# A change to a kernel

A Trainium2 kernel in raw Bass. Each change is traced through the code before it is run; then its result is given, and at the end why.

## The inputs

From the reference program:

~~~python
D_MODEL = 1024
BATCH = 1
SEQ = 1024
DEPTH = 2
DEC_BATCH = 8
DEC_SEQ = 16
PAST_LEN = 1024
CHUNK = 64
Q_BLOCK = 128
N_EVEN = (DEPTH + 1) // 2
N_ODD = DEPTH // 2
DN_ALPHA = (2.0 * DEPTH) ** 0.25
DN_BETA = (8.0 * DEPTH) ** -0.25
LN_EPS = 1e-5
NORM_EPS = 1e-6
ROPE_THETA = 500000.0
MLA_HEADS = 8
MLA_Q_LORA = 256
MLA_KV_LORA = 256
MLA_NOPE = 64
MLA_ROPE = 32
MLA_V = 64
MLA_SCALE = (MLA_NOPE + MLA_ROPE) ** -0.5
RET_HEADS = 8
RET_DK = 64
RET_DV = 64
RET_THETA = 10000.0
GLA_HEADS = 4
GLA_DK = 64
GLA_DV = 128
GLA_LOW_RANK = 16
GLA_GATE_NORM = 16.0
SWA_HEADS = 8
SWA_KV_HEADS = 2
SWA_GROUP = SWA_HEADS // SWA_KV_HEADS
SWA_HD = 64
WINDOW = 128
WINDOW_CHUNKS = WINDOW // CHUNK
SWA_ROT = SWA_HD // 4
SWA_SCALE = SWA_HD ** -0.5
D_FF = 2816
CONV_W = 3
EVEN_SIZES = (MLA_Q_LORA, MLA_KV_LORA, MLA_ROPE, RET_HEADS * RET_DK, RET_HEADS * RET_DK, RET_HEADS * RET_DV, RET_HEADS * RET_DV)
IN_EVEN = sum(EVEN_SIZES)
IN_ODD = sum(ODD_SIZES)
~~~

The reference program's inputs, by name, type and shape:

~~~text
x_prompt: float32 [1, 1024, 1024]
x_sample: float32 [8, 16, 1024]
cache_mla_ckv: float32 [1, 8, 1024, 256]
cache_mla_kpe: float32 [1, 8, 1024, 32]
state_ret: float32 [1, 8, 8, 64, 64]
state_gla: float32 [1, 8, 4, 64, 128]
cache_swa_k: float32 [1, 8, 128, 2, 64]
cache_swa_v: float32 [1, 8, 128, 2, 64]
state_ffn_conv: float32 [2, 8, 2, 5632]
w_in_even: float32 [1, 1024, 2592]
mla_q_norm: float32 [1, 256]
mla_w_uq: float32 [1, 256, 768]
mla_kv_norm: float32 [1, 256]
mla_w_ukv: float32 [1, 256, 1024]
ret_norm: float32 [1, 512]
w_out_even: float32 [1, 1024, 1024]
w_in_odd: float32 [1, 1024, 2320]
gla_w_a2: float32 [1, 16, 256]
gla_b_a: float32 [1, 256]
gla_norm: float32 [1, 512]
swa_sinks: float32 [1, 8]
w_out_odd: float32 [1, 1024, 1024]
ffn_w_up: float32 [2, 1024, 5632]
ffn_conv_w: float32 [2, 3, 5632]
ffn_conv_b: float32 [2, 5632]
ffn_w_down: float32 [2, 2816, 1024]
ln_mix_g: float32 [2, 1024]
ln_mix_b: float32 [2, 1024]
ln_ffn_g: float32 [2, 1024]
ln_ffn_b: float32 [2, 1024]
~~~

## The kernel

This version passes the check below. Parts that the changes do not touch are left out, as marked.

~~~python
from contextlib import contextmanager
import numpy as np
import concourse.bass as bass
from concourse import mybir
F = mybir.dt.float32
R = mybir.dt.float32r
ACT = mybir.ActivationFunctionType
ALU = mybir.AluOpType
AX = mybir.AxisListType
P = 128
D = 1024
KD = D // P
SEQ = 1024
TP = SEQ // P
NT = TP + 1
TOK = NT * P
# ... lines 17 to 22 left out
NEG = -1e30
MLA_H, MLA_C, NOPE, ROPE = 8, 256, 64, 32
MLA_SCALE = (NOPE + ROPE) ** -0.5
HD = 64
# ... lines 27 to 31 left out
class Chain:
    def __init__(self, eng, sem):
        self.eng, self.sem, self.done, self.n, self.i, self.per = eng, sem, 0, 0, None, 0
    def __call__(self, ins):
        self.n += 1
        ins.then_inc(self.sem, 1)
        self.eng.wait_ge(self.sem, self.done + self.n + (0 if self.i is None else self.i * self.per))
    @contextmanager
    def loop(self, count, per):
# ... lines 41 to 44 left out
        assert self.n == per, (str(self.sem), "links in a turn:", self.n)
        self.done, self.n, self.i = self.done + count * per, 0, None
class Ctx:
    def __init__(self, nc, A):
        self.nc, self.A = nc, A
    def sb(self, name, shape, dt=F):
        return self.nc.alloc_sbuf_tensor(name, shape, dt)
    def sem(self, name):
        return self.nc.alloc_semaphore(name=name)
def one(ap, i):
    return ap[bass.ds(i, 1)].squeeze(0)
class Split:
    def __init__(self, c, name, n, width, src, ring=4):
# ... lines 58 to 61 left out
        self.ld = [c.sem(f"{name}_loaded{s}") for s in range(ring)]
        self.w_hi = c.sem(name + "_hi_done")
        self.w_split = [c.sem(f"{name}_split_{e}") for e in ("pool", "dve")]
    def load(self, sp, i=0):
# ... lines 66 to 68 left out
    def make_hi(self, act, i=0, ks=None):
        for k in ks or range(self.n):
            act.wait_ge(self.ld[k % self.ring], i * (self.n // self.ring) * 16 + (k // self.ring + 1) * 16)
            self.c.nc.scalar.activation(self.hi[:, k, :], self.raw[:, k % self.ring, :], ACT.Copy).then_inc(self.w_hi, 1)
    def free_slots(self, pool):
        for split in self.w_split:
            pool.sem_inc(split, self.ring // 2)
# ... lines 76 to 80 left out
    def wait(self, pe, k, i=0):
# ... lines 82 to 91 left out
        last = mm3(c.nc, out, (c.xTh[:, k, xs], c.xTl[:, k, xs]), (w.hi[:, k, cols], w.lo[:, k, cols]),
                   k == 0, k == KD - 1)
    return last
def phase_start(c):
    nc, A = c.nc, c.A
    ld, hi, ms = c.sem("start_loaded"), c.sem("start_hi"), c.sem("start_done")
# ... lines 98 to 101 left out
    with nc.Block() as block:
        @block.sync
        def _(sp):
            sp.dma_start(c.ident[:], A["ident"]).then_inc(ms, 16)
            sp.dma_start(c.masks[:], A["masks"]).then_inc(ms, 16)
# ... lines 107 to 109 left out
        def _(act):
            act.wait_ge(ld, 16)
            for k in range(KD):
                s = slice(k * TOK, (k + 1) * TOK)
                nc.scalar.activation(hif[:, s], rawf[:, s], ACT.Copy).then_inc(hi, 1)
# ... lines 115 to 120 left out
def phase_latents(c, M):
    nc, A, PS = c.nc, c.A, c.PS
# ... lines 123 to 128 left out
    prj, ev, tr, tev, kp = (c.sem("lat_" + s) for s in ("projected", "evacuated", "transposed", "latT_ready", "kpe_projected"))
    rs_in, rs_out, nd, ld, outs, dch, ach = (c.sem("lat_" + s) for s in
                                       ("squares", "rstd", "normed", "consts", "stored", "dve", "act"))
    with nc.Block() as block:
        @block.sync
        def _(sp):
# ... lines 135 to 141 left out
            sp.dma_start(A["o_kpe"], M.KT[64:96, :]).then_inc(outs, 16)
# ... lines 143 to 148 left out
        def _(pe):
            for t in range(NT):
                if t >= 2:
                    pe.wait_ge(ev, t - 1)
                project_tile(c, pe, w, t, PS[:, t % 2, :], slice(0, 512)).then_inc(prj, 1)
# ... lines 154 to 160 left out
            for t in range(NT):
# ... lines 162 to 165 left out
                last.then_inc(tr, 1)
        @block.scalar
        def _(act):
            w.make_hi(act)
            for t in range(NT):
                act.wait_ge(prj, t + 1)
# ... lines 172 to 176 left out
                nc.scalar.activation(lat[:, t, :], PS[:, t % 2, :], ACT.Copy).then_inc(ev, 1)
# ... lines 178 to 181 left out
            for t in range(NT):
                act.wait_ge(tr, t + 1)
                nc.scalar.activation(M.latT[:, :, t * P:(t + 1) * P],
                                     PS[:, 6 + t % 2, :].rearrange("p (q n) -> p q n", q=4), ACT.Copy).then_inc(tev, 1)
        @block.vector
        def _(dve):
            link = Chain(dve, dch)
# ... lines 189 to 199 left out
            for g in range(3):
                dve.wait_ge(kp, g + 1)
                xs = slice(g * GRP, (g + 1) * GRP)
                nc.vector.tensor_tensor(M.KT[64:96, xs], PS[64:96, 2 + g, 0:GRP], M.T[64:96, xs], ALU.mult)
                link(nc.vector.tensor_tensor(tmp[64:96, :], PS[96:128, 2 + g, 0:GRP], M.T[96:128, xs], ALU.mult))
                link(nc.vector.tensor_tensor(M.KT[64:96, xs], M.KT[64:96, xs], tmp[64:96, :], ALU.add))
            nc.vector.tensor_copy(M.ckv_s[:], lat[:, TP, 256:512]).then_inc(kp, 1)
def softmax_max(nc, dve, link, mx, nm, scores, scale):
    link(nc.vector.tensor_reduce(out=mx, in_=scores, axis=AX.X, op=ALU.max))
    return nc.vector.tensor_scalar(nm, mx, -scale, None, ALU.mult)
def phase_mla_prompt(c, M):
    nc, A, PS = c.nc, c.A, c.PS
    V = c.sb("mla_v", [P, TP, 512])
    QH = c.sb("mla_qT", [P, 2, TOK])
    KTb = c.sb("mla_kTb", [P, SEQ])
    KT = (M.KT, KTb)
    wq = c.sb("mla_wq", [P, 2, 2, P])
    wk = c.sb("mla_wk", [P, 2, 2, NOPE])
    wkT = c.sb("mla_wkT", [NOPE, 2, 256])
    tmp = c.sb("rope_tmp", [P, GRP])
    Pb = c.sb("mla_p", [P, 2, D])
# ... lines 221 to 232 stand in the diff
        return PS[:, 2 * (u % 2):2 * (u % 2) + 2, :].rearrange("p b n -> p (b n)")[:, 0:(u % TP + 1) * P]
    def bank(x, n):
        return BANKS[n] if x == 0 else 7
    with nc.Block() as block:
        @block.gpsimd
# ... lines 238 to 257 stand in the diff
                for s in range(2):
                    last = nc.tensor.matmul(PS[:, t % 2, :], M.latT[:, 2 + s, tok(t)], M.wuv[:, s, :], start=s == 0, stop=s == 1)
                last.then_inc(vp, 1)
            pe.wait_ge(vr, TP)
            with pe.Fori(0, MLA_H // 2) as r:
# ... lines 263 to 279 stand in the diff
                    last.then_inc(ap_, 1)
# ... lines 281 to 287 stand in the diff
                    n = (i + 1) * P
# ... lines 289 to 297 stand in the diff
                        pe.wait_ge(pta, TP * r + 4 * (u // TP) + u % TP - 3)
                def transposes(u):
                    pe.wait_ge(ex, U * r + u + 1)
                    if u:
                        evacuated(u - 1)
                    for b in range(u % TP + 1):
                        last = nc.tensor.transpose(PS[:, 4 + b // 4, tok(b % 4)], Pb[:, u % 2, tok(b)], c.ident[:])
                    last.then_inc(tr, 1)
                def values(u):
                    x, i = u // TP, u % TP
                    pe.wait_ge(ow, U * r + u + 1)
                    for b in range(i + 1):
# ... lines 310 to 316 stand in the diff
                scores(0)
                for u in range(U):
# ... lines 319 to 331 stand in the diff
                        values(u - 1)
                evacuated(U - 1)
                values(U - 1)
        @block.scalar
        def _(act):
            for t in range(TP):
                act.wait_ge(vp, t + 1)
                nc.scalar.activation(V[:, t, :], PS[:, t % 2, :], ACT.Copy).then_inc(vr, 1)
# ... lines 340 to 350 stand in the diff
                    nc.scalar.activation(M.qabs[:, :, bass.ds(2 * r + x, 1), :].squeeze(2),
                                         PS[:, 7 if x else 5, 0:256].rearrange("p (s n) -> p s n", s=2), ACT.Copy).then_inc(ar, 1)
                def softmax(u):
                    if u >= 2:
                        act.wait_ge(tr, U * r + u - 1)
                    act.wait_ge(nms, U * r + u + 1)
                    nc.scalar.activation(Pb[:, u % 2, 0:(u % TP + 1) * P], scored(u), ACT.Exp, bias=nm[:, u % 4:u % 4 + 1], scale=MLA_SCALE,
                                         accum_out=rs[:, u % 4:u % 4 + 1]).then_inc(ex, 1)
                for n in range(5):
                    chunk(0, n)
                absorbed(0)
                softmax(0)
                for u in range(U):
# ... lines 364 to 372 stand in the diff
                        nc.scalar.activation(PTs[:, u % 2, 4:i + 1, :], PS[:, 5, 0:(i - 3) * P].rearrange("p (b n) -> p b n", n=P),
                                             ACT.Copy).then_inc(pta, 1)
        @block.vector
        def _(dve):
            link = Chain(dve, dch)
            nc.vector.tensor_copy(KTb[64:96, :], M.KT[64:96, 0:SEQ]).then_inc(kcp, 1)
# ... lines 379 to 385 stand in the diff
                    link(nc.vector.tensor_tensor(tmp[64:96, :], PS[96:128, bank(x, n), 0:GRP], M.T[96:128, xs], ALU.mult))
                    link(nc.vector.tensor_tensor(q, q, tmp[64:96, :], ALU.add))
                    dve.sem_inc(cd, 1)
                    if g == 2:
                        link(nc.vector.tensor_copy(M.qpe[64:96, bass.ds(2 * r + x, 1), :].squeeze(1), QH[64:96, x, TP * P:]))
                def largest(u):
                    dve.wait_ge(sc, U * r + u + 1)
                    link(softmax_max(nc, dve, link, mx[:, u % 4:u % 4 + 1], nm[:, u % 4:u % 4 + 1], scored(u), MLA_SCALE))
                    dve.sem_inc(nms, 1)
                def finish(u):
                    x, i = u // TP, u % TP
                    link(nc.vector.reciprocal(ri[:, u % 4:u % 4 + 1], rs[:, u % 4:u % 4 + 1]))
                    dve.wait_ge(pv, U * r + u + 1)
                    link(nc.vector.tensor_scalar(c.XM[:, i, bass.ds((2 * r + x) * 64, 64)], PS[:, 6, 0:64],
                                                 ri[:, u % 4:u % 4 + 1], None, ALU.mult))
                    dve.sem_inc(ow, 1)
                for n in range(3):
                    chunk(0, n)
                largest(0)
                for u in range(U):
                    if u + 1 < U:
                        largest(u + 1)
                    if u < 3:
                        chunk(1, u)
                    m = min(u % TP + 1, 4)
                    dve.wait_ge(tr, U * r + u + 1)
                    nc.vector.tensor_copy(PTs[:, u % 2, 0:m, :], PS[:, 4, 0:m * P].rearrange("p (b n) -> p b n", n=P)).then_inc(ptd, 1)
# ... lines 413 to 415 left out
def phase_mla_sample(c, M):
    nc, A, PS = c.nc, c.A, c.PS
    NK = PAST // P + 1
# ... lines 419 to 428 left out
    names = ("k_loaded", "k_loaded1", "own_loaded", "v_loaded", "q_ready", "scored", "max_ready", "exp_done", "transposed", "pT_ready", "pv_done", "o_ready",
             "o_transposed", "oT_ready", "uv_done", "dve")
    (kl0, kl1, ol_, vl, qd, sc, nms, ex, tr, pt, pv, orr, otr, otd, uv, dch) = (c.sem("ms_" + s) for s in names)
    rcd = c.sem("ms_reciprocal")
    kl = (kl0, kl1)
    scored = PS[:, 0:3, :].rearrange("p b n -> p (b n)")[:, 0:NK * P]
    def ge(eng, sem, v):
        if not isinstance(v, int) or v > 0:
            eng.wait_ge(sem, v)
    def slots(eng, step):
        step(0, 0, True, False, False)
        step(1, 1, True, True, False)
        with eng.Fori(0, NB // 2 - 2) as r:
# ... lines 442 to 447 left out
    with nc.Block() as block:
        @block.gpsimd
        def _(pool):
            for started in (otr, otd):
                pool.sem_inc(started, 1)
            pool.dma_start(ckv[:], A["c_ckv"][0]).then_inc(vl, 16)
            with pool.Fori(0, NB - 1) as b:
                pool.wait_ge(pv, b + 1)
                pool.dma_start(ckv[:], one(A["c_ckv"], b + 1)).then_inc(vl, 16)
        @block.sync
        def _(sp):
            sp.dma_start(M.KT[96:97, 0:NB * P], A["mla_own"]).then_inc(ol_, 16)
            def load(b, s):
                sp.dma_start(ckvT[:, s], one(A["c_ckvT"], b)).then_inc(kl[s], 16)
                sp.dma_start(kpeT[s][64:96, 0:PAST], one(A["c_kpeT"], b)).then_inc(kl[s], 16)
            load(0, 0)
            load(1, 1)
            with sp.Fori(0, NB // 2 - 1) as r:
                for s in range(2):
                    sp.wait_ge(sc, 2 * r + s + 1)
                    load(2 * r + 2 + s, s)
        @block.tensor
        def _(pe):
            def step(b, s, now, last1, last2):
                if now:
                    pe.wait_ge(kl[s], b * 16 + (32 - 16 * s))
                    pe.wait_ge(qd, b + 1)
                    ge(pe, ex, b)
                    for g in range(3):
                        n = P if g == 2 else 512
                        for q in range(2):
                            rhs = M.latT[:, 2 + q, TP * P:] if g == 2 else ckvT[:, s, q, g * 512:(g + 1) * 512]
                            nc.tensor.matmul(PS[:, g, 0:n], qb[:, s, q, :], rhs, start=q == 0, stop=False)
                        rhs = M.KT[64:97, TP * P:] if g == 2 else kpeT[s][64:96, g * 512:(g + 1) * 512]
                        last = nc.tensor.matmul(PS[:, g, 0:n], qpb[64:97 if g == 2 else 96, s, :], rhs, start=False, stop=True)
                    last.then_inc(sc, 1)
                if last2:
# ... lines 485 to 489 left out
                    last.then_inc(pv, 1)
                if last1:
                    pe.wait_ge(ex, b)
                    for k in range(NK):
                        last = nc.tensor.transpose(PS[:, 3 + k // 4, (k % 4) * P:(k % 4 + 1) * P], Pb[:, 1 - s, k * P:(k + 1) * P], c.ident[:])
                    last.then_inc(tr, 1)
# ... lines 496 to 509 left out
        def _(act):
            def step(b, s, now, last1, last2):
                if now:
                    act.wait_ge(nms, b + 1)
                    nc.scalar.activation(Pb[:, s, :], scored, ACT.Exp, bias=nm[:, s:s + 1], scale=MLA_SCALE, accum_out=rs[:, s:s + 1]).then_inc(ex, 1)
                if last1:
                    act.wait_ge(tr, b)
                    nc.scalar.activation(PTs[:, 1 - s, 4:NK, :], PS[:, 4:6, :].rearrange("p b n -> p (b n)")[:, 0:(NK - 4) * P]
                                         .rearrange("p (b n) -> p b n", n=P), ACT.Copy).then_inc(pt, 1)
# ... lines 519 to 526 left out
        def _(dve):
# ... lines 528 to 533 left out
            def step(b, s, now, last1, last2):
                if now:
                    dve.wait_ge(sc, b + 1)
                    nc.vector.tensor_reduce(out=mx[:, s:s + 1], in_=scored, axis=AX.X, op=ALU.max).then_inc(dch, 1)
                    dve.wait_ge(dch, b + 1)
                    nc.vector.tensor_scalar(nm[:, s:s + 1], mx[:, s:s + 1], -MLA_SCALE, None, ALU.mult).then_inc(nms, 1)
                    if not isinstance(b, int) or b + 1 < NB:
                        prepare(b + 1, 1 - s)
                if last2:
                    dve.wait_ge(pv, b - 1)
# ... lines 544 to 546 left out
                if last1:
                    dve.wait_ge(tr, b)
# ... lines 549 to 556 left out
def phase_linear(c, ret, G=None):
    nc, A, PS = c.nc, c.A, c.PS
# ... lines 559 to 570 left out
    S = c.sb(tag + "_state", [DK, 3, P])
# ... lines 572 to 591 left out
    (cl, prj, qkr, vgr, tr, qkT, sc, ptr, kv, sr, pv, orr, sti, sto, td, vmr, s0l, outs, s1r, dch, ach, qz, s0f, scr) = (c.sem(f"{tag}_{s}") for s in names)
# ... lines 593 to 596 left out
    with nc.Block() as block:
# ... lines 598 to 609 left out
        def _(pool):
            for started in (prj, td, s0f, qkT, ptr, orr, outs):
                pool.sem_inc(started, 1)
# ... lines 613 to 626 left out
        def _(pe):
            with pe.Fori(0, TURNS) as i:
                def transposes(t):
# ... lines 630 to 633 left out
                    last.then_inc(tr, 1)
                def scores(t):
# ... lines 636 to 640 left out
                    last.then_inc(sc, 1)
# ... lines 642 to 653 left out
                def outputs(t):
# ... lines 655 to 669 left out
                    last.then_inc(pv, 1)
                for s in range(NT + 3):
                    if s < NT:
# ... lines 673 to 675 left out
                        project_tile(c, pe, w, s, PS[:, s % 2, 0:W], slice(0, W), i).then_inc(prj, 1)
# ... lines 677 to 683 left out
        def _(act):
            act.wait_ge(qz, 1)
            with act.Fori(0, TURNS) as i:
                act.wait_ge(prj, 9 * i + 1)
# ... lines 688 to 696 left out
                for s in range(NT + 3):
                    if s < NT:
                        act.wait_ge(prj, 9 * i + s + 2)
# ... lines 700 to 702 left out
                    if 0 <= s - 1 < NT:
                        t = s - 1
                        act.wait_ge(tr, 9 * i + t + 1)
# ... lines 706 to 708 left out
                        if ret:
                            nc.scalar.activation(QK[:, t % 3], PS[:, 2, 0:2 * P].rearrange("p (q n) -> p q n", q=2), ACT.Copy).then_inc(qkT, 1)
                        else:
                            nc.scalar.activation(QK[:, t % 3, 0, :], PS[0:64, 2, 0:P], ACT.Copy)
                            nc.scalar.activation(QK[:, t % 3, 1, :], PS[64:128, 2, 0:P], ACT.Copy).then_inc(qkT, 1)
                    if 0 <= s - 3 < NT:
                        t = s - 3
                        act.wait_ge(pv, 9 * i + t + 1)
                        nc.scalar.activation(os_[:, t, :], PS[:, 5, 0:P], ACT.Copy).then_inc(orr, 1)
# ... lines 718 to 722 left out
                if ret:
                    for h in range(2):
                        act.dma_start(one(A["o_ret_p"], 2 * i + h), S[64 * h:64 * h + 64, TP % 3, 64 * h:64 * h + 64]).then_inc(outs, 16)
                else:
                    act.dma_start(one(A["o_gla_p"], i), S[:, TP % 3, :]).then_inc(outs, 16)
# ... lines 728 to 735 left out
        def _(dve):
            link = Chain(dve, dch)
            dve.wait_ge(cl, 80 if ret else 16)
            with link.loop(TURNS, 55 if ret else 42) as i:
                w.make_lo(dve, nc.vector, 1, i)
                hs = lambda ap: ap.unsqueeze(1).broadcast_to([P, 4, ap.shape[-1]])
                def rotate(t):
                    dve.wait_ge(vgr, 9 * i + t + 1)
                    if ret:
# ... lines 745 to 751 left out
                        dve.sem_inc(qkr, 1)
                    else:
# ... lines 754 to 757 left out
                        dve.sem_inc(qkr, 1)
                def scale_state(t):
                    link(nc.vector.tensor_scalar(Sc[:, t % 2, :], S[:, t % 3, :], G.dec[:, bass.ds(i * 24 + 3 * t, 1)], None, ALU.mult))
                    dve.sem_inc(scr, 1)
                def mask_and_state(t):
                    dve.wait_ge(sc, 9 * i + t + 1)
                    m = (tris if t == TP else tri).unsqueeze(1).broadcast_to([P, HH, P])
                    nc.vector.tensor_tensor(PT[:, t % 2], PS[:, 3:3 + HH, 0:P], m, ALU.mult).then_inc(ptr, 1)
                    if t < TP:
# ... lines 767 to 776 left out
                        dve.sem_inc(sr, 1)
                    else:
# ... lines 779 to 788 left out
                        dve.sem_inc(s1r, 1)
                        dve.wait_ge(pv, 9 * i + 9)
                        dve.sem_inc(s0f, 1)
                dve.wait_ge(outs, 16 * N_OUT * i + 1)
                link(nc.vector.memset(S[:, 0, :], 0.0))
                dve.sem_inc(sr, 1)
# ... lines 795 to 811 left out
                dve.sem_inc(sti, 1)
# ... lines 813 to 818 left out
                dve.sem_inc(td, 1)
def phase_gates(c, G):
    nc, A, PS = c.nc, c.A, c.PS
# ... lines 822 to 827 left out
    (cl, prj, gr, on, lg, gt, su, srd, dn, dch, ach, _) = (c.sem("gate_" + s) for s in names)
    with nc.Block() as block:
# ... lines 830 to 840 left out
        def _(pe):
            for q in range(3):
# ... lines 843 to 846 left out
                last.then_inc(prj, 1)
# ... lines 848 to 862 left out
                last = nc.tensor.matmul(PS[0:64, 1, NB * h:NB * h + NB], g[:, TP, 64 * h:64 * h + 64], c.masks[:, c.at["OWN8"]:c.at["OWN8"] + NB],
                                        start=True, stop=True, skip_group_check=True)
# ... lines 865 to 867 left out
        def _(act):
            w.make_hi(act)
            act.wait_ge(on, 1)
            for q in range(3):
                act.wait_ge(prj, q + 1)
                nc.scalar.activation(gaT[0:16, q * GRP:(q + 1) * GRP], PS[0:16, q, 0:GRP], ACT.Copy).then_inc(gr, 1)
# ... lines 874 to 902 left out
def phase_swa(c):
    nc, A, PS = c.nc, c.A, c.PS
    W = 384
    NK = NB + 1
# ... lines 907 to 910 left out
    KT = c.sb("swa_kT", [HD + 8, TOK])
# ... lines 912 to 923 left out
    (cl, chl, prj, qkr, vr, tr, qkT, sc, nms, ex, ptt, ptr, pta, pv, ow, outs, dch, cpy, ko) = (c.sem("swa_" + s) for s in names)
# ... lines 925 to 930 left out
    with nc.Block() as block:
        @block.sync
        def _(sp):
# ... lines 934 to 937 left out
            sp.dma_start(KT[HD:HD + 8, :], A["swa_k_rows"]).then_inc(cl, 16)
# ... lines 939 to 941 left out
            with sp.Fori(0, 2) as i:
                sp.wait_ge(pv, UN * i + 1)
                sp.dma_start(cK[0:HD, :], one(A["c_swa_kT"], i)).then_inc(chl, 16)
                sp.dma_start(cV[:], one(A["c_swa_v"], i)).then_inc(chl, 16)
# ... lines 946 to 948 left out
        def _(pool):
            for started in (pv, qkT, ow, prj, outs):
                pool.sem_inc(started, 1)
# ... lines 952 to 954 left out
        def _(pe):
            with pe.Fori(0, 2) as i:
                def project(t):
# ... lines 958 to 963 left out
                    last.then_inc(prj, 1)
                def transposes(t):
# ... lines 966 to 970 left out
                    last.then_inc(tr, 1)
                def scores(t):
# ... lines 973 to 978 left out
                    last.then_inc(sc, 1)
                def p_transposes(t):
                    pe.wait_ge(ex, UN * i + t + 1)
                    pe.wait_ge(ow, UN * i + t + 1)
# ... lines 983 to 989 left out
                def values(t):
                    nb = 1 if t == 0 else 2
                    pe.wait_ge(ptr, UN * i + t + 1)
                    pe.wait_ge(vr, 9 * i + t + 1)
# ... lines 994 to 997 left out
                    last.then_inc(pv, 1)
                def sample_scores_of(h):
                    if h:
                        pe.wait_ge(ex, UN * i + TP + h)
# ... lines 1002 to 1008 left out
                    last.then_inc(sc, 1)
                def sample_transposes(h):
                    n = TP + h
                    pe.wait_ge(ex, UN * i + n + 1)
                    if h:
                        pe.wait_ge(ptr, UN * i + n)
                        pe.wait_ge(pta, 4 * i + h)
# ... lines 1016 to 1018 left out
                def sample_values(h):
                    n = TP + h
                    pe.wait_ge(ptr, UN * i + n + 1)
                    pe.wait_ge(pta, 4 * i + h + 1)
                    pe.wait_ge(ow, UN * i + n + 1)
# ... lines 1024 to 1026 left out
                    last.then_inc(pv, 1)
                for s in range(SLOTS):
                    if s == 1:
                        pe.wait_ge(cl, 80)
                    if s < NT:
                        if s >= 2:
                            pe.wait_ge(qkr, 9 * i + s - 1)
                            pe.wait_ge(vr, 9 * i + s - 1)
# ... lines 1035 to 1050 left out
        def _(act):
            w.make_hi(act)
            with act.Fori(0, 2) as i:
                act.wait_ge(outs, 32 * i + 1)
                def softmax(n, heads, cols):
                    act.wait_ge(nms, UN * i + n + 1)
# ... lines 1057 to 1065 left out
                    last.then_inc(ex, 1)
                for s in range(SLOTS):
                    if s < NT:
                        act.wait_ge(prj, 9 * i + s + 2)
                        nc.scalar.activation(v[:, s, :], PS[:, s % 2, 320:384], ACT.Copy).then_inc(vr, 1)
                    if 0 <= s - 1 < NT:
                        t = s - 1
                        act.wait_ge(tr, 9 * i + t + 1)
# ... lines 1074 to 1077 left out
                        nc.scalar.activation(KT[0:HD, t * P:(t + 1) * P], PS[0:64, 3, 0:P], ACT.Copy).then_inc(qkT, 1)
# ... lines 1079 to 1082 left out
                    if s == FIRST:
                        act.wait_ge(ko, 2 * i + 2)
                        act.wait_ge(vr, 9 * i + 9)
                        act.dma_start(one(A["o_swa_k"], i), kro[:]).then_inc(outs, 16)
                        act.dma_start(one(A["o_swa_v"], i), v[:, TP - 1:NT, :]).then_inc(outs, 16)
                    if 0 <= s - FIRST - 1 < 4:
                        n = TP + s - FIRST - 1
                        act.wait_ge(ptt, UN * i + n + 1)
                        nc.scalar.activation(PTs[:, n % 2, 4:NK, :], PS[:, 4:6, :].rearrange("p b n -> p (b n)")[:, 0:(NK - 4) * P]
                                             .rearrange("p (b n) -> p b n", n=P), ACT.Copy).then_inc(pta, 1)
        @block.vector
        def _(dve):
# ... lines 1095 to 1097 left out
            with link.loop(2, 104) as i:
                hs = lambda ap: ap.unsqueeze(1).broadcast_to([P, 5, ap.shape[-1]])
                def rotate(t):
                    dve.wait_ge(vr, 9 * i + t + 1)
# ... lines 1102 to 1108 left out
                    dve.sem_inc(qkr, 1)
                    if t >= TP - 1:
# ... lines 1111 to 1113 left out
                        dve.sem_inc(ko, 1)
                def attend(n):
                    dve.wait_ge(sc, UN * i + n + 1)
# ... lines 1117 to 1130 left out
                    dve.sem_inc(nms, 1)
# ... lines 1132 to 1138 left out
                def write_out(n):
                    dve.wait_ge(pv, UN * i + n + 2)
# ... lines 1141 to 1147 left out
                    dve.sem_inc(ow, 1)
# ... lines 1149 to 1163 left out
class Norm:
    def __init__(self, c, tag, gain, bias):
# ... lines 1166 to 1171 left out
        self.ep, self.var, self.std, self.rs, self.nd, self.gd, self.xr = (c.sem(tag + s) for s in names)
    def set_eps(self, dve):
        self.nc.vector.memset(self.eps[:], LN_EPS).then_inc(self.ep, 1)
    def stats(self, dve, link, t):
# ... lines 1176 to 1180 left out
        dve.sem_inc(self.var, 1)
# ... lines 1182 to 1187 left out
    def rstd(self, dve, link, t):
# ... lines 1189 to 1192 left out
        dve.sem_inc(self.rs, 1)
# ... lines 1194 to 1205 left out
def phase_mix_out(c, layer):
    nc, A, PS = c.nc, c.A, c.PS
# ... lines 1208 to 1215 left out
    (gl, xl, xu, mt, mh, ml, om, xt, xh, xlo, dch) = (c.sem(tag + s) for s in names)
    xl = (xl, c.sem(tag + "x_loaded1"))
    resid = A["x_in"] if layer == 0 else A["x1"]
    flat = lambda a, b: PS[:, a:b, :].rearrange("p b n -> p (b n)")
    with nc.Block() as block:
# ... lines 1221 to 1275 left out
        def _(act):
            def mix_hi(t):
# ... lines 1278 to 1280 left out
                nc.scalar.activation(mTh[:, t % 2].rearrange("p k n -> p (k n)"), flat(0, 2), ACT.Copy).then_inc(mh, 1)
            def x_hi(t):
                act.wait_ge(xt, t + 1)
                nc.scalar.activation(c.xTh[:, :, t * P:(t + 1) * P], flat(6, 8).rearrange("p (k n) -> p k n", n=P), ACT.Copy).then_inc(xh, 1)
# ... lines 1285 to 1297 left out
        def _(dve):
# ... lines 1299 to 1311 left out
            for t in range(NT):
# ... lines 1313 to 1321 left out
                dve.sem_inc(xu, 1)
# ... lines 1323 to 1328 left out
def phase_ffn(c, layer):
    nc, A, PS = c.nc, c.A, c.PS
# ... lines 1331 to 1347 left out
    (cl, la, lb, ld, uh, us, dh, dsp, um, ur, c0, cvd, hl, sk, si, gr, ghd, gs, dm, ad, outs, dch) = (c.sem(tag + s) for s in names)
    lab = (la, lb)
    def ge(eng, sem, v):
        if not isinstance(v, int) or v > 0:
            eng.wait_ge(sem, v)
# ... lines 1353 to 1362 left out
    with nc.Block() as block:
# ... lines 1364 to 1379 left out
        def _(pool):
            for started in (ad, dm):
                pool.sem_inc(started, 1)
# ... lines 1383 to 1440 left out
        def _(act):
            def hi_up(j, ab):
                act.wait_ge(lab[ab], 16 * j + 16)
                ge(act, um, 6 * j + 3 * ab - 3)
                nc.scalar.activation(whi[:, ab].rearrange("p k n -> p (k n)"), wraw[:, ab, :], ACT.Copy).then_inc(uh, 1)
            def step(j, par):
                act.wait_ge(ld, 16 * j + 16)
                ge(act, dm, 9 * j - 9 + 1)
                nc.scalar.activation(dhi[:, par, :], draw[:], ACT.Copy).then_inc(dh, 1)
# ... lines 1450 to 1470 left out
                nc.scalar.activation(gh[:, par, :], gf[:], ACT.Copy).then_inc(ghd, 1)
# ... lines 1472 to 1478 left out
        def _(dve):
            def col4(j, n):
                return slice(4 * j + n, 4 * j + n + 1) if isinstance(j, int) else bass.ds(4 * j + n, 1)
            def conv(j, ab):
                dve.wait_ge(c0, 2 * j + ab + 1)
                nc.vector.scalar_tensor_tensor(cv[:, ab, 2:], u[:, ab, 1:UW - 1], cw[:, ab, col4(j, 1)], cv[:, ab, 2:], ALU.mult, ALU.add).then_inc(dch, 1)
                dve.wait_ge(dch, 2 * j + ab + 1)
                nc.vector.scalar_tensor_tensor(cv[:, ab, 2:], u[:, ab, 0:UW - 2], cw[:, ab, col4(j, 0)], cv[:, ab, 2:], ALU.mult, ALU.add).then_inc(cvd, 1)
            def gate(j):
# ... lines 1488 to 1490 left out
                nc.vector.tensor_tensor(gf[:, 0:SEQ], cv[:, 0, 2:US], cv[:, 1, 2:US], ALU.mult)
                new_a, new_b = (cv[:, ab, US:].rearrange("p (b t) -> p b t", b=NB)[:, :, 2:] for ab in range(2))
                nc.vector.tensor_tensor(gf[:, SEQ:].rearrange("p (b t) -> p b t", b=NB), new_a, new_b, ALU.mult).then_inc(gr, 1)
# ... lines 1494 to 1506 left out
            with dve.Fori(0, (NJ - 2) // 2) as r:
# ... lines 1508 to 1518 left out
def phase_ffn_norm(c, layer):
    nc, A, PS = c.nc, c.A, c.PS
# ... lines 1521 to 1524 left out
    (cl, xt, xh, xlo, dch, outs) = (c.sem(tag + s) for s in names)
# ... lines 1526 to 1528 left out
    with nc.Block() as block:
# ... lines 1530 to 1553 left out
        def _(act):
            for t in range(NT + 3):
                if more and t >= 3:
                    s = t - 3
                    act.wait_ge(xt, s + 1)
                    nc.scalar.activation(c.xTh[:, :, s * P:(s + 1) * P], flat(2 * (s % 2), 2 * (s % 2) + 2).rearrange("p (k n) -> p k n", n=P),
                                         ACT.Copy).then_inc(xh, 1)
# ... lines 1561 to 1564 left out
        def _(dve):
            link = Chain(dve, dch)
# ... lines 1567 to 1582 left out
def build(nc, A, mask_columns, stages=99):
    c = Ctx(nc, A)
    c.at = mask_columns
    c.xTh = c.sb("xT_hi", [P, KD, TOK], R)
    c.xTl = c.sb("xT_lo", [P, KD, TOK], R)
    c.XM = c.sb("x_or_mix", [P, NT, D])
    c.ident = c.sb("ident", [P, P])
    c.PS = nc.alloc_psum_tensor("psum", [P, 8, 512], F)
    c.masks = c.sb("masks", list(A["masks"].shape))
    def run(phase, *args):
        with nc.cleanup_on_exit():
            phase(c, *args)
    run(phase_start)
    with nc.cleanup_on_exit():
        M = Bag()
        M.latT = c.sb("latT", [P, 4, TOK])
        M.KT = c.sb("mla_kT", [P, TOK])
# ... lines 1600 to 1606 stand in the diff
        if stages > 1:
            run(phase_mla_prompt, M)
        if stages > 2:
            run(phase_mla_sample, M)
    if stages > 3:
        run(phase_linear, True)
    if stages > 4:
        run(phase_mix_out, 0)
    if stages > 5:
        run(phase_ffn, 0)
    if stages > 6:
        run(phase_ffn_norm, 0)
    if stages > 7:
        with nc.cleanup_on_exit():
            G = Bag()
            G.eB = c.sb("gla_eB", [P, NT, 256])
# ... lines 1623 to 1630 left out
        run(phase_mix_out, 1)
        run(phase_ffn, 1)
        run(phase_ffn_norm, 1)
def rope_angles(pos, dim, theta):
    inv = (np.float32(1.0) / (np.float32(theta) ** (np.arange(0, dim, 2, dtype=np.float32) / np.float32(dim)))).astype(np.float32)
    ang = pos.astype(np.float32)[:, None] * inv[None, :]
    return np.cos(ang).astype(np.float32), np.sin(ang).astype(np.float32)
def constants():
    tok = np.arange(P)
    pos = np.concatenate([np.arange(SEQ), np.tile(PAST + np.arange(ST), NB)])
    stream = tok // ST
    out = {"ident": np.eye(P, dtype=np.float32)}
    m = {}
    tri = (tok[:, None] <= tok[None, :]).astype(np.float32)
    m["TRI"] = tri
    m["TRIS"] = tri * (stream[:, None] == stream[None, :])
# ... lines 1647 to 1656 stand in the diff
        parts, at = [], 0
        for n in members:
            full = np.zeros((rows, m[n].shape[1]), np.float32)
            full[:m[n].shape[0]] = m[n]
            cols[n] = at
# ... lines 1662 to 1667 stand in the diff
        for half in range(2):
            qr[2 * e + half, e] = tok // 64 == half
        kr[2 * e, e:TP:2, 64:] = NEG
        kr[2 * e + 1, 1 - e:TP:2, :64] = NEG
    qr[:, 2] = (np.arange(NB)[:, None] == stream[None, :])[:, None]
    kr[:, TP] = NEG * (np.arange(NB)[:, None] != stream[None, :])
    out["swa_q_rows"], out["swa_k_rows"] = qr.reshape(8, -1), kr.reshape(8, -1)
    out["swa_c_rows"] = NEG * (np.arange(NB)[:, None] != np.repeat(np.arange(NB), P)[None, :])
    cos, sin = rope_angles(pos, ROPE, 500000.0)
    out["kpe_tab"] = np.concatenate([cos.T, cos.T, -sin.T, sin.T], 0)
    tiles = lambda a: np.ascontiguousarray(a.reshape(NT, P, -1).transpose(1, 0, 2))
    cos, sin = rope_angles(pos, HD, 10000.0)
    out["ret_cos"] = tiles(np.concatenate([cos, cos], 1))
    out["ret_sin"] = tiles(np.concatenate([-sin, sin], 1))
    cos, sin = rope_angles(pos, HD // 4, 500000.0)
    out["swa_tab"] = tiles(np.concatenate([cos, cos, -sin, sin], 1))
    gamma = np.log(1.0 - 2.0 ** (-5.0 - np.arange(8)))
    pw = np.zeros((P, 2, 4, 4))
    gd = np.zeros((P, 4, 2, P))
    for kind, (local, length) in enumerate(((tok, P), (tok % ST, ST))):
# ... lines 1688 to 1695 left out
    return {n: np.ascontiguousarray(a, dtype=np.float32) for n, a in out.items()}, cols
def layout(x):
    f = {n: np.asarray(a) for n, a in x.items()}
    out = {}
    xs = np.concatenate([f["x_prompt"].reshape(SEQ, D), f["x_sample"].reshape(P, D)])
# ... lines 1701 to 1708 left out
    uq = f["mla_w_uq"][0].reshape(2, P, MLA_H, 96)
    uq = np.concatenate([uq, uq[..., 80:96], uq[..., 64:80]], -1)
    out["w_uq"] = uq.transpose(2, 1, 0, 3)
    ukv = f["mla_w_ukv"][0].reshape(2, P, MLA_H, 128)
    out["w_uk"] = ukv[..., :64].transpose(2, 1, 0, 3)
    out["w_ukT"] = ukv[..., :64].transpose(2, 3, 0, 1).reshape(MLA_H, 64, 256)
# ... lines 1715 to 1752 left out
OUTPUTS = {
    "o_y": (NT, P, D), "o_ckv_p": (SEQ, 256), "o_ckv_s": (P, 256), "o_kpe": (ROPE, TOK),
# ... lines 1755 to 1758 left out
def returned(o):
# ... lines 1760 to 1769 left out
    kp, ks, vp, vs = kv
    c = np.ascontiguousarray
    return (c(y[:SEQ].reshape(1, SEQ, D)), c(y[SEQ:].reshape(NB, ST, D)), o["o_ckv_p"].reshape(1, 1, SEQ, 256),
            c(kpe[:SEQ]).reshape(1, 1, SEQ, ROPE), o["o_ret_p"][None, None], o["o_gla_p"][None, None], c(kp), c(vp),
            c(conv[:, :2]).reshape(2, 1, 2, 2 * FF), o["o_ckv_s"].reshape(1, NB, ST, 256), c(kpe[SEQ:]).reshape(1, NB, ST, ROPE),
            o["o_ret_s"][None], o["o_gla_s"][None], c(ks), c(vs), c(conv[:, 2:]).reshape(2, NB, 2, 2 * FF))
# ... lines 1776 to 1781 left out
    A = {n[3:]: nc.dram_tensor(n, a.shape, mybir.dt.from_np(a.dtype), kind="ExternalInput").ap() for n, a in arrays.items()}
    for n, shape in OUTPUTS.items():
        A[n] = nc.dram_tensor(n, shape, F, kind="ExternalOutput").ap()
# ... lines 1785 to 1788 left out
~~~

## The check

Each version is built for the chip and then run in the instruction-level simulator with its race detector on. The run must end, and the outputs must be finite and agree with the reference within bounds. A version can fail by a data race, a semaphore race, a deadlock, NaN or inf, wrong values, a read of memory that it has not written, or a refusal by the build. The simulator fills memory that was never written with NaN and refuses most reads of bytes that still belong to an earlier tile.

## Change 1, to the kernel above

~~~diff
--- before.py
+++ after.py
@@ -221,12 +221,14 @@
     PTs = c.sb("mla_pT", [P, 2, TP, P])
     mx, nm, rs, ri = (c.sb("mla_" + s, [P, 4]) for s in ("mx", "nm", "rs", "ri"))
     names = ("wv_loaded", "wA_loaded", "wB_loaded", "v_projected", "v_ready", "projected", "chunk_act", "chunk_dve", "key_rope",
-             "abs_projected", "abs_ready", "scored", "max_ready", "exp_done", "transposed", "pT_dve", "pT_act", "pv_done", "o_written", "dve")
-    (wvl, wla, wlb, vp, vr, prj, ca, cd, kcp, ap_, ar, sc, nms, ex, tr, ptd, pta, pv, ow, dch) = (c.sem("mla_" + s) for s in names)
+             "abs_projected", "abs_ready", "scored", "max_ready", "exp_done", "transposed", "pT_dve", "pT_act", "pv_done", "o_written", "dve", "wk_loaded", "keys_projected")
+    (wvl, wla, wlb, vp, vr, prj, ca, cd, kcp, ap_, ar, sc, nms, ex, tr, ptd, pta, pv, ow, dch, wkl, kd) = (c.sem("mla_" + s) for s in names)
     wl = (wla, wlb)
     U = 2 * TP
     CHUNKS = (2, 0, 1, 3, 4)
     BANKS = (0, 1, 2, 3, 7)
+    N = (5, 3)
+    ROWS = 96 + TP
     def tok(i):
         return slice(i * P, (i + 1) * P)
     def scored(u):
@@ -238,20 +240,27 @@
         def _(pool):
             pool.sem_inc(ap_, 2)
             pool.sem_inc(ow, 1)
+            pool.sem_inc(kd, 1)
         @block.sync
         def _(sp):
             sp.dma_start(M.wuv[:], A["w_uv"]).then_inc(wvl, 16)
-            sp.dma_start(M.rows[:], A["mla_rows"]).then_inc(wvl, 16)
-            with sp.Fori(0, MLA_H // 2) as r:
+            sp.dma_start(M.KT[96:ROWS, 0:SEQ], A["mla_k_rows"]).then_inc(wvl, 16)
+            sp.dma_start(KTb[96:ROWS, :], A["mla_k_rows"]).then_inc(wvl, 16)
+            for x in range(2):
+                sp.dma_start(QH[96:ROWS, x, 0:SEQ], A["mla_q_rows"]).then_inc(wvl, 16)
+            for r in range(MLA_H // 2):
                 for x in range(2):
                     h = 2 * r + x
                     sp.wait_ge(ap_, h + 1)
+                    if x == 0:
+                        sp.wait_ge(kd, r + 1)
+                        for y in range(2):
+                            sp.dma_start(wk[:, :, y, :], one(A["w_uk"], 2 * r + y)).then_inc(wkl, 16)
                     sp.dma_start(wq[:, x], one(A["w_uq"], h)).then_inc(wl[x], 16)
-                    sp.dma_start(wk[:, x], one(A["w_uk"], h)).then_inc(wl[x], 16)
                     sp.dma_start(wkT[:, x], one(A["w_ukT"], h)).then_inc(wl[x], 16)
         @block.tensor
         def _(pe):
-            pe.wait_ge(wvl, 32)
+            pe.wait_ge(wvl, 80)
             for t in range(TP):
                 if t >= 2:
                     pe.wait_ge(vr, t - 1)
@@ -263,17 +272,24 @@
                 def project(x, n):
                     g = CHUNKS[n]
                     if x == 1 and n:
-                        pe.wait_ge(ca, 10 * r + 5 + n)
-                        pe.wait_ge(cd, 6 * r + 3 + min(n, 3))
+                        pe.wait_ge(ca, 8 * r + 5 + n)
+                        pe.wait_ge(cd, 6 * r + 3 + n)
+                    if n == 3:
+                        pe.wait_ge(wkl, 32 * r + 32)
                     for s in range(2):
                         if g < 3:
                             last = nc.tensor.matmul(PS[:, bank(x, n), 0:GRP], wq[:, x, s, :], M.latT[:, s, g * GRP:(g + 1) * GRP], start=s == 0, stop=s == 1)
                         else:
                             ks = slice((g - 3) * 512, (g - 2) * 512)
-                            last = nc.tensor.matmul(PS[0:64, bank(x, n), :], wk[:, x, s, :], M.latT[:, 2 + s, ks], start=s == 0, stop=s == 1)
+                            last = nc.tensor.matmul(PS[:, bank(x, n), :], wk[:, s, :, :].rearrange("p x n -> p (x n)"), M.latT[:, 2 + s, ks],
+                                                    start=s == 0, stop=s == 1)
                     last.then_inc(prj, 1)
+                    if n == 4:
+                        pe.sem_inc(kd, 1)
                 def absorb(x):
-                    pe.wait_ge(ca, 10 * r + 5 * x + (5 if x else 1))
+                    pe.wait_ge(ca, 8 * r + (8 if x else 1))
+                    if x:
+                        pe.wait_ge(cd, 6 * r + 6)
                     for s in range(2):
                         last = nc.tensor.matmul(PS[:, 7 if x else 5, tok(s)], wkT[:, x, tok(s)], QH[0:64, x, TP * P:], start=s == 0, stop=s == 1,
                                                 skip_group_check=True)
@@ -281,7 +297,7 @@
                 def scores(u):
                     x, i = u // TP, u % TP
                     if i == 0:
-                        pe.wait_ge(ca, 10 * r + 5 * x + 5)
+                        pe.wait_ge(ca, 8 * r + (8 if x else 5))
                         pe.wait_ge(cd, 6 * r + 3 * x + 3)
                         if x:
                             pe.wait_ge(kcp, 1)
@@ -289,9 +305,8 @@
                     for a in range(0, n, 512):
                         b = min(a + 512, n)
                         bk = 2 * (u % 2) + a // 512
-                        nc.tensor.matmul(PS[:, bk, 0:b - a], QH[0:96, x, tok(i)], KT[x][0:96, a:b], start=True, stop=b < n)
-                    nc.tensor.matmul(PS[:, bk, b - a - P:b - a], M.rows[0:1, c.at["ROW"]:c.at["ROW"] + P],
-                                     M.rows[0:1, c.at["NEG"]:c.at["NEG"] + P], start=False, stop=True).then_inc(sc, 1)
+                        last = nc.tensor.matmul(PS[:, bk, 0:b - a], QH[0:ROWS, x, tok(i)], KT[x][0:ROWS, a:b], start=True, stop=True)
+                    last.then_inc(sc, 1)
                 def evacuated(u):
                     pe.wait_ge(ptd, U * r + u + 1)
                     if u % TP >= 4:
@@ -310,7 +325,7 @@
                         last = nc.tensor.matmul(PS[:, 6, 0:64], PTs[:, u % 2, b, :], V[:, b, bass.ds((2 * r + x) * 64, 64)],
                                                 start=b == 0, stop=b == i)
                     last.then_inc(pv, 1)
-                pe.wait_ge(wl[0], 48 * r + 48)
+                pe.wait_ge(wl[0], 32 * r + 32)
                 for n in range(5):
                     project(0, n)
                 absorb(0)
@@ -319,13 +334,13 @@
                     if u + 1 < U:
                         scores(u + 1)
                     if u == 0:
-                        pe.wait_ge(wl[1], 48 * r + 48)
+                        pe.wait_ge(wl[1], 32 * r + 32)
                         pe.wait_ge(ar, 2 * r + 1)
-                    if u < 5:
+                    if u < 3:
                         project(1, u)
-                    if u == 5:
+                    if u == 3:
                         absorb(1)
-                    if u == 6:
+                    if u == 4:
                         pe.wait_ge(ar, 2 * r + 2)
                     transposes(u)
                     if u:
@@ -340,11 +355,12 @@
             with act.Fori(0, MLA_H // 2) as r:
                 def chunk(x, n):
                     g = CHUNKS[n]
-                    act.wait_ge(prj, 10 * r + 5 * x + n + 1)
+                    act.wait_ge(prj, 8 * r + 5 * x + n + 1)
                     if g < 3:
                         last = nc.scalar.activation(QH[0:64, x, g * GRP:(g + 1) * GRP], PS[0:64, bank(x, n), 0:GRP], ACT.Copy)
                     else:
-                        last = nc.scalar.activation(KT[x][0:64, (g - 3) * 512:(g - 2) * 512], PS[0:64, bank(x, n), :], ACT.Copy)
+                        for y in range(2):
+                            last = nc.scalar.activation(KT[y][0:64, (g - 3) * 512:(g - 2) * 512], PS[64 * y:64 * y + 64, bank(x, n), :], ACT.Copy)
                     last.then_inc(ca, 1)
                 def absorbed(x):
                     act.wait_ge(ap_, 2 * r + x + 3)
@@ -364,9 +380,9 @@
                     i = u % TP
                     if u + 1 < U:
                         softmax(u + 1)
-                    if u < 5:
+                    if u < 3:
                         chunk(1, u)
-                    if u == 5:
+                    if u == 3:
                         absorbed(1)
                     if i >= 4:
                         act.wait_ge(tr, U * r + u + 1)
@@ -379,7 +395,7 @@
             with link.loop(MLA_H // 2, 78) as r:
                 def chunk(x, n):
                     g = CHUNKS[n]
-                    dve.wait_ge(prj, 10 * r + 5 * x + n + 1)
+                    dve.wait_ge(prj, 8 * r + 5 * x + n + 1)
                     xs = slice(g * GRP, (g + 1) * GRP)
                     q = QH[64:96, x, xs]
                     nc.vector.tensor_tensor(q, PS[64:96, bank(x, n), 0:GRP], M.T[64:96, xs], ALU.mult)
@@ -1600,7 +1616,6 @@
         M.T = c.sb("mla_tab", [P, TOK])
         M.ckv_s = c.sb("ckv_new", [P, 256])
         run(phase_latents, M)
-        M.rows = c.sb("mla_rows", list(A["mla_rows"].shape))
         M.qabs = c.sb("q_abs", [P, 2, MLA_H, P])
         M.qpe = c.sb("q_pe", [P, MLA_H, P])
         M.wuv = c.sb("w_uv", [P, 2, 512])
@@ -1647,10 +1662,8 @@
     m["MID"] = tri - (tok[:, None] < 64).astype(np.float32)
     m["OWN8"] = (stream[:, None] == np.arange(NB)[None, :]).astype(np.float32)
     m["SEL"] = np.stack([tok < 64, tok >= 64, tok >= 0], 1).astype(np.float32)
-    m["ROW"] = (tok[None, :] < 64) * np.ones((1, 1), np.float32)
-    m["NEG"] = NEG * (tok[None, :] >= 64)
     m["OWN"] = NEG * (stream[None, :] != np.arange(NB)[:, None]).reshape(1, NB * P)
-    groups = {"masks": ("TRI", "TRIS", "MID", "OWN8", "SEL"), "mla_rows": ("ROW", "NEG"), "mla_own": ("OWN",)}
+    groups = {"masks": ("TRI", "TRIS", "MID", "OWN8", "SEL"), "mla_own": ("OWN",)}
     cols = {}
     for group, members in groups.items():
         rows = max(m[n].shape[0] for n in members)
@@ -1662,6 +1675,9 @@
             at += full.shape[1]
             parts.append(full)
         out[group] = np.concatenate(parts, 1)
+    chunk = np.arange(SEQ)[None, :] // 64
+    out["mla_q_rows"] = 1.0 * (chunk == 2 * np.arange(TP)[:, None])
+    out["mla_k_rows"] = NEG * (chunk == 2 * np.arange(TP)[:, None] + 1)
     qr = np.zeros((8, 3, 4, P))
     kr = np.zeros((8, NT, P))
     for e in range(2):
~~~

### Trace

1. Hunks in order.
- Names: semaphores `wkl`, `kd`; constants `N` (never used in the printed lines) and `ROWS` = 96 + 8 = 104.
- Pool: `kd` starts at 1.
- Sync: mask rows go to partitions 96:104 of `M.KT`, `KTb` and `QH[:, x]`. The loop becomes a Python one, and `wk` is loaded once per head pair.
- PE: `wvl` 80; `project` produces two heads' keys in one 128-partition output; `prj` and `ca` go from 10 to 8 a turn; `absorb(1)` also waits `cd`; `scores` contracts 104 rows with no mask matmul; `wl` 32 a turn; projections at u < 3, `absorb(1)` at u = 3, the `ar` wait at u = 4.
- ACT: `chunk` fills both `KT[y]`; schedule moved likewise. DVE: `prj` base 8.
- Build: `M.rows` gone. Constants: `ROW`, `NEG` columns gone, `mla_q_rows`, `mla_k_rows` added.

2. Names and initial loads. The names tuple gains two strings (20 to 22) and the unpacking gains `wkl, kd`. `wvl` receives `M.wuv`, `M.KT`, `KTb` and `QH` twice: 5 × 16 = 80, matching `pe.wait_ge(wvl, 80)`. Both row arrays are [8, 1024], and each destination is 8 partitions by `SEQ` columns. `KTb` and `QH` are 128 partitions tall, so 104 fits.

3. Are all 104 contraction rows written before `scores(0)` reads them? `QH` 0:64 comes from ACT, awaited by `ca` 8r+5. Rows 64:96 come from DVE, awaited by `cd` 6r+3. Rows 96:104 come by DMA under `wvl`. `M.KT` 64:96 comes from the latents phase and 0:64 from ACT `chunk(0,3..4)`. For `KTb`, DVE's copy is covered by `kcp`, and `ca` 8r+8 covers its rows 0:64. Query columns reach only `tok(7)`, so the unloaded sample columns of rows 96:104 stay unread; `absorb` takes `QH[0:64]` only.

4. Is the mask the same function? The old one added NEG where query < 64 and key >= 64 in the diagonal block. The new one has q row j equal to 1 in chunk 2j, and k row j equal to NEG in chunk 2j+1. For i = 3, queries 384..447 are chunk 6, so only row 3 is 1, and keys 448..511 (chunk 7) get NEG. Queries in chunk 7 match no row. For i = 7 with keys 512..1023, row 7 hits chunk 15 only. All other products are finite times zero. The values equal the old mask. Every matmul is its own group with `start=True, stop=True`, one bank each, and `sc` rides on the last one.

5. Paired key projection. `wk` is [128, s, y, 64]; the DMA fills `wk[:, :, y, :]` with [128, 2, 64]. `wk[:, s]` flattens to 128 columns, head 2r in 0:64 and 2r+1 in 64:128. The output is 128 × 512 fp32, one bank. ACT copies `PS[64*y:64*y+64]` to `KT[y][0:64]`; a 64:128 PSUM read with an output at partition 0 is the form already used in `QK[:, t % 3, 1, :]` from `PS[64:128, 2, 0:P]`. The operands are fp32, with no narrow PSUM write.

6. Counts. PE gives `prj` 5 + 3 = 8 a turn. ACT and DVE wait 8r+5x+n+1: for x = 0, 1..5 on ACT and 1..3 on DVE; for x = 1, 6..8; in turn 3 the last is 32 = 4 × 8. `ca` rises 8 a turn, `cd` 6. `project(1,1)` waits `ca` 8r+6 and `cd` 6r+4, the first x = 1 chunk on both engines. `project(1,2)` waits 8r+7 and 6r+5. DVE's chunks are unchanged in number, so the 78 links a turn stand.

7. Bank 7. `project(0,4)` writes it; ACT's `chunk(0,4)` is the fifth `ca`, awaited in `scores(0)` before `project(1,0)`. `project(1,2)` is followed by `absorb(1)` into the same bank, after `ca` 8r+8 and `cd` 6r+6: both readers are done. The next turn's `project(0,4)` comes after PE's `ar` 2r+2 wait at u = 4. Bank 5 keeps its `ar` 2r+1 wait before `transposes(0)`. Banks 0..3 at a new turn: PE has waited for `ex` of unit 15 in `transposes(15)`, and exp waited `nms`, behind DVE's maximum. No reader is left.

8. Could ACT overwrite `KTb` too early, now that odd keys are written at the turn's start? The last reader is `scores(15)` of the previous turn. ACT's `softmax(15)` waited `nms`, which follows `sc` for unit 15, and ACT then waits `prj` 8r+4. The odd keys then lie untouched until `scores(8)`; nothing in units 0..7 writes `KTb`.

9. Could `wk` be reloaded while matmuls read it? `pe.sem_inc(kd, 1)` stands after `last.then_inc(prj, 1)` with no wait between. By the Trainium skill's PSUM page, an increment executed by the sequencer shows dispatch, not completion. So `kd` alone would permit the turn-1 DMA during `project(0,4)`.

10. Step 9's suspicion needs the preceding line: `sp.wait_ge(ap_, h + 1)`. For r = 1, h = 2, it needs 3. The pool gave 2, so the third comes from `absorb(0)` of turn 0, attached to a matmul issued after `project(0,4)`. The TensorE page states that matmuls complete in program order, so that increment proves the `wk` reads finished. At r = 3 it needs 7 = 2 + 5, `absorb(0)` of turn 2. The weak `kd` signal is redundant; `ap_` protects the bytes.

11. Can different increments meet a `kd` or `wkl` wait? `kd` >= 1 is met by the pool. PE's first increment follows its `wkl` 32 wait, whose DMAs follow SP's `kd` wait. PE's second follows `wkl` 64, hence SP's wait for 2. For `wkl`, turn 1's transfers wait on `ap_` 3, and PE reaches that after passing `wkl` 32. Thus each full count has one source set. `wl[x]` gets `wq` and `wkT`, 32 a turn; its reload waits on `ap_` 2r+1+x, the absorb of the same x one turn back.

12. Deadlock? At u = 0 PE issues `scores(1)`, `project(1,0)`, `transposes(0)`. ACT does `softmax(1)`, `chunk(1,0)`; DVE `largest(1)`, `chunk(1,0)`, then waits `tr` 1. At u = 1 PE needs `ca` 6 and `cd` 4, both supplied in the other engines' u = 0. At u = 3 `absorb(1)` needs `ca` 8 and `cd` 6 from their u = 2, which need `scores(3)` (PE u = 2) and `transposes(1)`. ACT's `absorbed(1)` follows `softmax(4)`, whose scores PE issues before `absorb(1)`; its exp waits `tr` 3, already issued. It waits `ap_` 2r+4, which is 2 + 2 in turn 0. At u = 4 PE gets `ar` 2. At the end of a turn `absorb(0)` of the next needs only `wl` loads gated by older absorbs. No cycle appears.

13. Removed pieces. `M.rows` frees SBUF and nothing new is allocated. Printed uses of `c.at["ROW"]` and `c.at["NEG"]` are gone; the sample phase's hidden lines and the array-collecting lines are left out and are not judged. The sample phase rewrites `M.KT[96:97, 0:NB*P]`, 1024 columns, by its own DMA in a later block, replacing the mask row left there.

14. Weighing: counts, banks, mask values and buffer reuse all close. The riskiest access is the shared `wk` reload beside the unattached `kd` increment, closed by `sp.wait_ge(ap_, h + 1)`. Next is the early write of `KTb`, closed by `sc` through `nms` and by `prj`. The forecast is that the version should pass, with remaining doubt in the left-out lines.

Verdict before the run: it passes the check (chance of passing: 87 in 100).

### Result

The version passed the check. It also gave the right result on a Trainium2 chip.

## Why change 1 passed

A near version failed with a data race:

~~~text
PsumBankConflict: PSUM bank conflict (core 0): PE WRITE(psum) and the earlier DVE READ(psum) both use PSUM bank 7, partitions 64-95, and nothing orders them: the earlier instruction is DVE instruction #72 and engine PE is only synchronized with DVE instructions through #71.
Prior Instruction I-1547 : DVE TensorTensor wait:S[mla_projected]>=R[DVE_tmp_1544] out=[dt.float32@mla_qT_set+148992:[[2304, 32], [1, 384]]] in=[dt.float32@psum_set+265728:[[4096, 32], [1, 384]], dt.float32@mla_tab_set+74112:[[1152, 32], [1, 384]]] op=AluOpType.mult 
[cut]
~~~

From that version to this one:

~~~diff
--- before.py
+++ after.py
@@ -249,5 +249,5 @@
             for x in range(2):
                 sp.dma_start(QH[96:ROWS, x, 0:SEQ], A["mla_q_rows"]).then_inc(wvl, 16)
-            with sp.Fori(0, MLA_H // 2) as r:
+            for r in range(MLA_H // 2):
                 for x in range(2):
                     h = 2 * r + x
@@ -289,4 +289,6 @@
                 def absorb(x):
                     pe.wait_ge(ca, 8 * r + (8 if x else 1))
+                    if x:
+                        pe.wait_ge(cd, 6 * r + 6)
                     for s in range(2):
                         last = nc.tensor.matmul(PS[:, 7 if x else 5, tok(s)], wkT[:, x, tok(s)], QH[0:64, x, TP * P:], start=s == 0, stop=s == 1,
~~~

The place most easily broken is bank 7 at `absorb(1)`. For x = 1 every projection uses bank 7, and DVE's `chunk(1, 2)` reads partitions 64:96 and 96:128 of it. `absorb(1)` then writes the same bank with all 128 partitions.

`project(1, n)` now runs only for n = 0 to 2, so its own wait `cd, 6 * r + 3 + n` ends at 6r+5. That proves only two of the three DVE chunks for x = 1. The added `pe.wait_ge(cd, 6 * r + 6)` in `absorb` proves the third. `ca` 8r+8 covers ACT's reads and does not prove DVE's `chunk(1, 2)`.

The passing kernel before the change had this order from `6 * r + 3 + min(n, 3)`, which reached 6r+6 at n = 3, ahead of `absorb(1)`. The change removes those two x = 1 key projections and the wait with them.

The near version lacks the new wait. Its message reports a PE write against the DVE mult read of bank 7, partitions 64-95, with PE synchronized only through #71 while the read is #72. The PE instruction is not named; it is likely `absorb(1)`.

The deciding rule is in the message and in the Trainium skill's PSUM page: two engines on one bank and quadrant must be ordered. The other difference, `for r` in place of `sp.Fori`, does not touch this order; its separate effect is not run.

The trace in hindsight. Step 7 decided it: `absorb(1)` enters bank 7 "after `ca` 8r+8 and `cd` 6r+6". Step 6 has the matching counts, 8 of `ca` and 6 of `cd` a turn. One sentence of step 12 is too narrow: `absorb(0)` of the next turn does not need "only `wl` loads", since it also waits `ca` 8r+1 and follows the `wkl` wait in `project(0, 3)`. Both are supplied without a cycle, so the step's conclusion stands. 

Step 14 ranks the `wk` reload and `KTb` as the riskiest accesses, while the near run shows the `cd` wait to be the one whose loss fails. The result settles the doubts on the mask rows, the paired keys and deadlock for this version. Whether `ap_` alone would protect `wk` is not run. Step 13 left hidden sample and array-collecting lines unjudged, and the pass shows no fault there.

To carry over. When a change removes steps from a sequence that reuses one PSUM bank, recount the last value that the remaining waits reach for each reading engine, and check that the next writer of the bank waits for every reader's last increment, directly or through another engine's wait.
